# A change to a kernel

A Trainium2 kernel in raw Bass. Each change is traced through the code before it is run; then its result is given, and at the end why.

## The inputs

From the reference program:

~~~python
D_MODEL = 2048
BATCH = 1
SEQ = 256
DEPTH = 1
CHUNK = 64
EPS = 1e-6
S5_GROUPS = 32
S5_GROUP_DIM = 16
S5_WIDTH = S5_GROUPS * S5_GROUP_DIM
S5_STATE = 64
S5_DT_MIN = 1e-3
S5_DT_MAX = 1e-1
HG_HEADS = 6
HG_DK = 128
HG_DV = 128
HG_KEY_WIDTH = HG_HEADS * HG_DK
HG_WIDTH = HG_HEADS * HG_DV
ML_HEADS = 4
ML_DH = 192
ML_WIDTH = ML_HEADS * ML_DH
ML_CONV = 4
MIX_WIDTH = S5_WIDTH + HG_WIDTH + ML_WIDTH
N_BRANCH = 3
FFN_DIM = 5632
FFN_CONV = 3
IN_WIDTHS = (S5_WIDTH,
             HG_KEY_WIDTH, HG_KEY_WIDTH,
             HG_WIDTH, HG_WIDTH,
             ML_WIDTH, ML_WIDTH, ML_WIDTH,
             ML_HEADS, ML_HEADS,
             N_BRANCH * D_MODEL)
IN_TOTAL = 12040
_first_inputs = first_inputs
_narrow_inputs = first_inputs
MLA_HEADS = 8
Q_LORA = 512
KV_LORA = 512
QK_NOPE = 128
QK_ROPE = 64
V_DIM = 128
ROPE_THETA = 10000.0
Q_BLOCK = 128
DIL_HEADS = 8
DIL_DIM = 128
DIL_PATTERNS = ((128, 1), (512, 4), (2048, 16))
DIL_BLOCK = 64
N_BRANCH_2 = 2
def setup_inputs(seed=0):
    out = dict(first_inputs(seed))
    for name, value in second_inputs(seed + 1).items():
        if name != "x":
            out[name + "_2"] = value
    return out
def setup_inputs(seed=0):
    import zlib
    import numpy as np
    out = dict(_drawn_inputs(seed))
    spreads = {}
    factors = {'g_mix_2': 8.0,
     'b_gate_2': 8.0,
     'g_cq_2': 8.0,
     'w_uq_2': 8.0,
     'g_ckv_2': 8.0,
     'w_ukv_2': 6.286,
     'g_q_nope_2': 8.0,
     'g_q_rope_2': 8.0,
     'g_k_nope_2': 8.0,
     'g_k_rope_2': 8.0,
     'g_q_dil_2': 64.0,
     'g_k_dil_2': 64.0,
     'w_o_mla_2': 6.285,
     'g_ffn_2': 29.765}
    for name, (base, spread) in spreads.items():
        noise = np.random.default_rng([zlib.crc32(name.encode()), seed]).standard_normal(out[name].shape)
        drawn = base * np.exp(spread * noise) if base else spread * noise
        out[name] = __import__('jax').numpy.asarray(drawn.astype(out[name].dtype))
    for name, factor in factors.items():
        out[name] = (out[name] * factor).astype(out[name].dtype)
    return out
~~~

## The kernel

This version passes the check below. Parts that the changes do not touch are left out, as marked.

~~~python
from contextlib import ExitStack
import numpy as np
import concourse.bass as bass
from concourse import mybir
F32 = mybir.dt.float32
R32 = mybir.dt.float32r
I32 = mybir.dt.int32
ALU = mybir.AluOpType
ACT = mybir.ActivationFunctionType
AX = mybir.AxisListType
P = 128
T = 256
# ... lines 13 to 16 left out
RING = 4
UNIT = KT * P
# ... lines 19 to 28 left out
FF = 5632
FF_TILES = FF // P
DOWN = FF_TILES // 4
# ... lines 32 to 60 left out
class Count:
# ... lines 62 to 69 left out
    def enter(self, i, per):
        self.base, self.k, self.i, self.per = self.base + self.k, 0, i, per
    def leave(self, rounds):
        assert self.k == self.per, (self.k, self.per)
        self.base, self.k, self.i, self.per = self.base + self.per * rounds, 0, None, 0
class Units:
    def __init__(self, landed, rounded, lowered, consumed, drained):
        self.pos = 0
        self.landed, self.rounded, self.lowered, self.consumed, self.drained = (
            [Count(s) for s in sems] for sems in (landed, rounded, lowered, consumed, drained))
    def next(self, drained=True, split=False):
        s = self.pos % RING
        self.pos += 1
        self.landed[s].add(16)
        before, free = self.consumed[s].value(), self.drained[s].value()
        self.consumed[s].add()
        if split:
            self.rounded[s].add()
            self.lowered[s].add()
        if drained:
            self.drained[s].add()
        return s, self.landed[s].value(), before, self.consumed[s].value(), free
    def enter(self, i, turns=1, drained=1, split=0):
        self.turns = turns
        for counts, per in ((self.landed, 16), (self.rounded, split), (self.lowered, split),
                            (self.consumed, 1), (self.drained, drained)):
            for c in counts:
                c.enter(i, per * turns)
    def leave(self, n):
        self.pos += (n - 1) * self.turns * RING
        for c in self.landed + self.rounded + self.lowered + self.consumed + self.drained:
            c.leave(n)
    def skip(self, n, drained=True, split=False):
        for _ in range(n):
            self.next(drained, split)
    def token_flags(self, odd):
        return [(q < 2) == odd for q in range(RING)]
    def token_banks(self, odd):
        return [(self.pos + q) % RING for q, kept in enumerate(self.token_flags(odd)) if kept]
    def skip_tokens(self, groups):
        for g in range(groups):
            for kept in self.token_flags(g % 2 == 1):
                self.next(kept, True)
    def all_drained(self):
        return [(c.sem, c.value()) for c in self.drained]
def build(nc, t, out):
    with ExitStack() as ctx:
        def sb(name, shape, dt=F32):
            return ctx.enter_context(nc.sbuf_tensor(name, shape, dt))
        def alias(name, base, shape, at=0):
            return nc.alloc_sbuf_tensor_at(name, shape, R32, offset=base + at * T * 4)
        ring = sb("ring", [P, RING, UNIT])
        ring_base = nc.sbuf_base - RING * UNIT * 4
        xT = sb("xT", [P, KT, T])
        hT = sb("hT", [P, KT, T])
        hT_base = nc.sbuf_base - KT * T * 4
        vec = sb("vec", [P, VCOLS])
        cst = sb("cst", [P, 3, P])
        pick = sb("pick", [P, 3, 2 * HEADS - 1])
        w_if = sb("w_if", [P, KT, 8])
        ones = sb("ones", [P, P])
        acol = sb("acol", [P, TB, ML])
        lb = sb("lb", [P, 4, HG])
        s5c = sb("s5c", [P, 16, S5_STATES])
        s5p = sb("s5p", [P, S5_STEPS, 2, S5_STATES])
        small = sb("small", [P, 2, 8])
        xms = sb("xms", [P, T])
        xrs = sb("xrs", [P, T])
        xtmp = sb("xtmp", [P, T])
        ARENA = nc.sbuf_bytes_remaining // 4 // 16 * 16
        arena = sb("arena", [P, ARENA])
        arena_base = nc.sbuf_base - ARENA * 4
        def tiles(at, n):
            assert at + n * T <= ARENA, (at + n * T, ARENA)
            return arena[:, at:at + n * T].rearrange("p (k t) -> p k t", t=T)
        w_low = alias("w_low", ring_base, [P, RING, UNIT])
        w_high = alias("w_high", arena_base, [P, RING, UNIT], 94)
        h_low = alias("h_low", hT_base, [P, KT, T])
        mix_high, mix_low = (alias(f"mix_{n}", arena_base, [P, KT, T], a) for n, a in (("high", 46), ("low", 62)))
        in2_early = alias("in2_early", hT_base, [P, 8, 2, T])
        in2_mid = alias("in2_mid", arena_base, [P, 3, 2, T], 88)
        in2_next = alias("in2_next", arena_base, [P, 1, 2, T], 126)
        in2_late = alias("in2_late", arena_base, [P, KT - LATE, 2, T], 44)
        in2 = [part[:, k] for part, n in ((in2_early, 8), (in2_mid, 3), (in2_next, 1), (in2_late, KT - LATE))
               for k in range(n)]
        in2_high, in2_low = [x[:, 0] for x in in2], [x[:, 1] for x in in2]
# ... lines 156 to 161 stand in the diff
        VN = arena[:, 34 * T:46 * T].rearrange("p (b h c) -> p b h c", b=TB, c=P)
        G = tiles(46 * T, 48)
        W = 94 * T
        CA, QH, KH = tiles(78 * T, 6), tiles(W + 6 * T, 6), tiles(W + 12 * T, 6)
        rows = arena[0:ML, W + 18 * T:W + 24 * T].rearrange("p (k t) -> p k t", t=T)
        MB, TH = tiles(W + 24 * T, 4), tiles(W + 28 * T, 4)
        PM = arena[:, 78 * T:84 * T].rearrange("p (h c) -> p h c", h=ML)
        HH, MSQ = CA, QH
        HK, HPR, HX1 = tiles(W, 6), tiles(W + 6 * T, 6), tiles(W + 12 * T, 6)
        HX0, HF, HQ = MT[:, CX0:CX0 + 6], MT[:, F0:F0 + 6], MT[:, Q0:Q0 + 6]
        PD = tiles(W + 18 * T, 6)
        PO = arena[:, W + 24 * T:W + 27 * T].rearrange("p (h c) -> p h c", h=HG)
        hmask = arena[:, W + 32 * T:W + 36 * T].bitcast(I32).rearrange("p (l c) -> p l c", l=8)
        HO, HSQ = HX1, HX0
        SR = tiles(W, S5_STATES)
        SI = tiles(OG0 * T, S5_STATES)
        turn_c, turn_s = tiles(W + 16 * T, 4), tiles(W + 20 * T, 4)
        tmp_r, tmp_i = tiles(W + 24 * T, 4), tiles(W + 28 * T, 4)
        GA = tiles(W + 32 * T, 4)
        powers = arena[:, 90 * T:94 * T].rearrange("p (j n a) -> p j n a", j=4, a=S5_SIDE)
        ACTS = tiles(0, FF_TILES)
        cv = tiles(126 * T, 4)
        sum2, square2 = arena[:, 128 * T:129 * T], arena[:, 129 * T:130 * T]
        final_rs, mix2_rs = arena[:, 52 * T:53 * T], arena[:, 53 * T:54 * T]
        P2 = tiles(0, 26)
        VD = arena[:, 26 * T:34 * T].rearrange("p (b h c) -> p b h c", b=TB, c=P)
        G2 = tiles(34 * T, 32)
        QN, QR, KN = tiles(66 * T, 8), tiles(74 * T, 4), tiles(78 * T, 8)
        VM = arena[:, 86 * T:94 * T].rearrange("p (b h c) -> p b h c", b=TB, c=P)
        LSQ, LMS, LRS = tiles(78 * T, 4), tiles(82 * T, 1), tiles(83 * T, 1)
        SQ, MS, RS = tiles(94 * T, 8), tiles(102 * T, 8), tiles(110 * T, 8)
        band = tiles(118 * T, 6)
        CQ, CKV, KR = P2[:, 0:4], P2[:, 4:8], P2[:, 8:10]
        QD, KD = P2[:, 10:18], P2[:, 18:26]
        OA = P2[:, 0:8]
        ES = [SQ[:, 0:2], SQ[:, 2:4]]
        PS = [SQ[:, 4:6], SQ[:, 6:8]]
        BS = [MS[:, 0:2], MS[:, 2:4]]
        bank = [ctx.enter_context(nc.psum_tensor(f"bank{i}", [P, 2, T], F32)) for i in range(8)]
        bank_row = [b[:].rearrange("p a t -> p (a t)") for b in bank]
        def sem(name):
            return ctx.enter_context(nc.semaphore(name))
        landed = [sem(f"unit_landed{s}") for s in range(RING)]
        rounded = [sem(f"unit_rounded{s}") for s in range(RING)]
        lowered = [sem(f"unit_lowered{s}") for s in range(RING)]
        consumed = [sem(f"unit_consumed{s}") for s in range(RING)]
        drained = [sem(f"bank_drained{s}") for s in range(RING)]
        x_landed = [sem(f"x_landed{g}") for g in range(4)]
        gain_landed, vec_landed, cst_landed = sem("mix_norm_landed"), sem("vec_landed"), sem("cst_landed")
        start_rounded, start_lowered = sem("start_rounded"), sem("start_lowered")
        start_squared, start_summed = sem("start_squared"), sem("start_squares_summed")
        factor_turned, mix_done, h_normed = sem("token_factor_turned"), sem("mix_function_done"), sem("h_normalised")
        hmask_landed, band_landed, x_stored = sem("hmask_landed"), sem("band_landed"), sem("x_stored")
        ones_set = sem("ones_set")
        dve_chain, act_chain = sem("dve_chain"), sem("act_chain")
        norm_squared, norm_summed = sem("norm_squared"), sem("norm_summed")
        norm_mean, norm_rooted, norm_done = sem("norm_mean"), sem("norm_rooted"), sem("norm_done")
        norm_rows, norm_spread = sem("norm_rows_ready"), sem("norm_rows_spread")
        conv_ready, conv_act, qk_ready = sem("ml_conv_ready"), sem("ml_conv_act"), sem("ml_qk_ready")
        if_summed, rows_abs, rows_log, rows_ready, rows_thr = (sem("ml_if_summed"), sem("ml_rows_abs"),
                                                               sem("ml_rows_log"), sem("ml_rows_ready"),
                                                               sem("ml_rows_threshold"))
        cast_done, cast_taken = sem("ml_broadcast_done"), sem("ml_broadcast_taken")
        ml_scored, ml_arg, ml_exp, ml_p = sem("ml_scored"), sem("ml_arg"), sem("ml_exp"), sem("ml_p")
        ml_den_taken = sem("ml_den_taken")
        ml_den, ml_rden, ml_num, ml_h = sem("ml_den"), sem("ml_rden"), sem("ml_num"), sem("ml_h")
        ml_done = sem("ml_done")
        hg_x, hg_scored, hg_taken, hg_out, hg_kept = (sem("hg_x"), sem("hg_scored"), sem("hg_taken"),
                                                      sem("hg_out"), sem("hg_kept"))
        hg_done = sem("hg_done")
        lb_arg, lb_exp = sem("hg_bound_arg"), sem("hg_bound_exp")
        s5_arg, s5_fn = sem("s5_arg"), sem("s5_function")
        s5_fed, s5_in, s5_states = sem("s5_fed"), sem("s5_input_kept"), sem("s5_states")
        s5_scaled, s5_tabled = sem("s5_input_scaled"), sem("s5_turns_made")
        s5_pre, s5_gelu = sem("s5_pre"), sem("s5_gelu")
        s5_gate, s5_done = sem("s5_gate"), sem("s5_done")
        silu_pair, ff_done, conv_made = sem("silu_pair"), sem("ff_act_done"), sem("ff_conv_made")
        x_normed, gains_made = sem("x_normalised"), sem("mix2_gains_made")
        raw_squared2, raw_summed2 = sem("raw_squared_with_gain"), sem("raw_squares_with_gain_summed")
        merged_rounded, merged_lowered = sem("merged_rounded"), sem("merged_lowered")
        raw_rounded, raw_lowered = sem("raw_rounded"), sem("raw_lowered")
# ... lines 243 to 245 left out
        down_drained = [sem(f"down_drained{b}") for b in range(2)]
# ... lines 247 to 263 left out
        X_NORM = dict(src=xT, ms=xms, rs=xrs, groups=[None], n=D)
# ... lines 265 to 286 left out
        def _(sp):
            units = Units(landed, rounded, lowered, consumed, drained)
            gains = VAT["mix_norm"] + KT
            def load_x(g):
                sp.dma_start(xT[:, 4 * g:4 * g + 4], t["xT"][:, 4 * g:4 * g + 4]).then_inc(x_landed[g], 16)
# ... lines 292 to 296 left out
            def stream(src, rounds, cols=UNIT):
                with sp.Fori(0, rounds) as i:
                    units.enter(i, drained=0)
                    for j in range(RING):
                        load(src[i * RING + j], cols)
                units.leave(rounds)
# ... lines 303 to 355 left out
            for a, b in stores:
                sp.wait_ge(down_drained[0], 1 + KT // 2 + (b + 1) // 2)
                if b > a + 1 or b % 2 == 0:
                    sp.wait_ge(down_drained[1], 1 + KT // 2 + b // 2)
                sp.dma_start(out[:, a:b], xT[:, a:b]).then_inc(x_stored, 16)
            sp.wait_ge(x_stored, 16 * len(stores))
        @block.tensor
        def _(pe):
            units = Units(landed, rounded, lowered, consumed, drained)
            down_free = [Count(s) for s in down_drained]
# ... lines 366 to 368 left out
            def mm(o, lhsT, rhs, first=True, last=True):
                return nc.tensor.matmul(o, lhsT, rhs, start=first, stop=last)
# ... lines 371 to 386 left out
            def rounds(n, body):
                with pe.Fori(0, n) as i:
                    units.enter(i)
                    for j in range(RING):
                        unit(body)
                units.leave(n)
            def rounds_split(n, body):
                with pe.Fori(0, n) as i:
                    units.enter(i, split=1)
                    for j in range(RING):
                        unit_split(body)
                units.leave(n)
            def mm3(o, s, c, high, low, first, last):
                c = slice(c * P, (c + 1) * P)
                mm(o, w_high[:, s, c], high, first, False)
                mm(o, w_high[:, s, c], low, False, False)
                return mm(o, w_low[:, s, c], high, False, last)
            def each(x):
                return [x[:, k] for k in range(KT)]
            def project_split(high, low, waits=None, at=0):
                def body(s):
                    for k in range(KT):
                        if waits:
                            waits(k)
                        last = mm3(bank[at + s][:, 0], s, k, high[k], low[k], k == 0, k == KT - 1)
# ... lines 412 to 427 left out
            def tokens(odd, high, low):
                banks = units.token_banks(odd)
                for s in banks:
                    pe.wait_ge(drained[s], units.drained[s].value())
                for q, kept in enumerate(units.token_flags(odd)):
                    s, _, _, _, _ = units.next(kept, True)
                    pe.wait_ge(lowered[s], units.lowered[s].value())
                    for b in range(TB):
                        o, tok = bank_row[banks[b]], slice(b * P, (b + 1) * P)
                        for j in range(4):
                            k, c = 4 * q + j, slice(512 * j, 512 * (j + 1))
                            mm(o, high[k][:, tok], w_high[:, s, c], k == 0, False)
                            mm(o, high[k][:, tok], w_low[:, s, c], False, False)
                            last = mm(o, low[k][:, tok], w_high[:, s, c], False, k == KT - 1)
                    last.then_inc(consumed[s], 1)
            def drained_all():
                for s, n in units.all_drained():
                    pe.wait_ge(s, n)
            raws = [0]
            def raw_unit(high, low, second=False):
                n = raws[0]
                raws[0] += 1
                def waits(k):
                    pe.wait_ge(raw_lowered, KT * n + k + 1)
                unit_split(project_split(high, low, waits))
                pe.wait_ge(raw_summed, (KT - 1) * raws[0])
                mm(bank[4][:, 0], ones[:], xms[:]).then_inc(norm_summed, 1)
                norm[0] += 1
                if second:
                    pe.wait_ge(raw_summed2, KT - 1)
                    mm(bank[5][:, 0], ones[:], sum2).then_inc(norm_summed, 1)
                    norm[0] += 1
            other_sums = [0]
            def sum_squares():
                n = NORMS[norm[0]]
                norm[0] += 1
                other_sums[0] += 1
                pe.wait_ge(norm_squared, other_sums[0])
                if "rows" in n:
                    parts = [x for parts in n["groups"] for x in parts]
                    for k, (one, sq) in enumerate(parts):
                        last = mm(bank[4][0:HEADS, 0], one, sq, k == 0, k == len(parts) - 1)
                    last.then_inc(norm_summed, 1)
                    return
                for g, parts in enumerate(n["groups"]):
                    for k, (one, sq) in enumerate(parts):
                        last = mm(bank[4 + g // 2][:, g % 2], one, sq, k == 0, k == len(parts) - 1)
                last.then_inc(norm_summed, 1)
            casts = [0]
            def spread_rows():
                rows_ = NORMS[norm[0] - 1]["rows"]
                casts[0] += 1
                pe.wait_ge(norm_rows, casts[0])
                for h in range(rows_):
                    last = mm(bank[4 + h // 2][:, h % 2], spread(h, rows_), xrs[0:rows_])
                last.then_inc(norm_spread, 1)
            def rows_back():
                pe.wait_ge(norm_done, norm[0])
            def banks_back():
                pe.wait_ge(norm_mean, norm[0])
            def turn_factor():
                for b in range(TB):
                    c = slice(b * ML, (b + 1) * ML)
                    last = mm(bank[RING + 1][:, 1, c], xrs[0:ML, b * P:(b + 1) * P], ident[0:ML, 0:ML])
                last.then_inc(factor_turned, 1)
            def down(m):
                pe.wait_ge(acts_lowered, SPLIT_UP * (m + 1))
                with pe.Fori(0, 8) as i:
                    units.enter(i, turns=2, drained=0, split=1)
                    for c in down_free:
                        c.enter(i, 1)
                    for b in range(2):
                        pe.wait_ge(down_drained[b], down_free[b].value())
                        down_free[b].add()
                        for q in range(4):
                            s, _, _, _, _ = units.next(False, split=True)
                            pe.wait_ge(lowered[s], units.lowered[s].value())
                            for k in range(DOWN):
                                n = q * DOWN + k
                                if n == SPLIT_UP:
# ... lines 508 to 515 stand in the diff
                    c.leave(8)
            mix_highs, mix_lows = each(mix_high), each(mix_low)
            unit_split(project_split(mix_highs, mix_lows, lambda k: pe.wait_ge(start_lowered, k + 1), at=RING))
            for j in range(1, RING):
                unit_split(project_split(mix_highs, mix_lows, at=RING))
                if j == 2:
                    norm[0] += 1
                    pe.wait_ge(ones_set, 1)
                    pe.wait_ge(start_summed, 1)
                    for k in range(4):
                        last = mm(bank[RING][:, 1], ones[:], hT[:, k], k == 0, k == 3)
                    last.then_inc(norm_summed, 1)
            for j in range(RING):
                unit_split(project_split(mix_highs, mix_lows), bank_used=False)
            unit_split(project_split(mix_highs, mix_lows))
            pe.wait_ge(cst_landed, 48)
            pe.wait_ge(norm_done, 1)
            turn_factor()
            unit_split(project_split(mix_highs, mix_lows))
            for g in range(3):
                tokens(g % 2 == 1, mix_highs, mix_lows)
            rounds_split(6, project_split(mix_highs, mix_lows))
            pe.wait_ge(h_normed, KT)
            for g in range(2):
                for k in range(KT):
                    last = mm(bank[7][0:ML, g], w_if[:, k, g * ML:(g + 1) * ML], hT[:, k], k == 0, k == KT - 1)
            last.then_inc(if_summed, 1)
            pe.wait_ge(conv_act, 1)
            for part in range(2):
                s = take()
                if part:
                    pe.wait_ge(qk_ready, 1)
                for h in range(ML):
                    for o, q0, q1, e in PIECES[h]:
                        for n, (k, _, _, _) in enumerate(PIECES[h]):
                            c = (2 * h + n) * ML_DH + e
                            last = mm(bank[4 + o // 2][q0:q1, o % 2], ring[:, s, c:c + q1 - q0], CA[:, k],
                                      n == 0, n == 1)
                last.then_inc(consumed[s], 1)
                unit(project)
            unit(project)
            pe.wait_ge(rows_ready, 1)
            pe.wait_ge(qk_ready, 2)
            for b in range(TB):
                mm(bank[4][:, 0, b * ML:(b + 1) * ML], rows[:, 2, b * P:(b + 1) * P], ident[0:ML, 0:ML])
            for h in range(ML):
                last = mm(bank[5 + h // 2][:, h % 2], spread(h, ML), rows[:, 3])
            last.then_inc(cast_done, 1)
            unit(project)
            pe.wait_ge(rows_thr, 1)
            pe.wait_ge(cast_taken, 1)
            for h in range(ML):
                last = mm(bank[5 + h // 2][:, h % 2], spread(h, ML), rows[:, 5])
            last.then_inc(cast_done, 1)
            unit(project)
            pe.wait_ge(cast_taken, 2)
            for h in range(ML):
                for b in range(TB):
                    for n, (k, p0, p1, _) in enumerate(PIECES[h]):
                        last = mm(bank[4 + h][:, b, b * P:T], KH[p0:p1, k, b * P:(b + 1) * P],
                                  QH[p0:p1, k, b * P:T], n == 0, n == 1)
                last.then_inc(ml_scored, 1)
            unit(project)
            unit(project)
            pe.wait_ge(ml_p, ML)
            for h in range(ML):
                mm(bank[4 + h // 2][:, h % 2], ones[:], PM[:, h, 0:T], True, False)
                last = mm(bank[4 + h // 2][:, h % 2, P:T], ones[:], PM[:, h, T:T + P], False, True)
            last.then_inc(ml_den, 1)
            unit(project)
            pe.wait_ge(ml_den_taken, 1)
            vals = VN[:, :, 6:12].rearrange("p b h c -> p b (h c)")
            for h in range(ML):
                for k, p0, p1, e in PIECES[h]:
                    c = h * ML_DH + e
                    mm(bank[4 + k // 2][p0:p1, k % 2], vals[:, 0, c:c + p1 - p0], PM[:, h, 0:T], True, False)
                    last = mm(bank[4 + k // 2][p0:p1, k % 2, P:T], vals[:, 1, c:c + p1 - p0],
                              PM[:, h, T:T + P], False, True)
            last.then_inc(ml_num, 1)
# ... lines 595 to 601 left out
            for lvl in range(9):
# ... lines 603 to 606 left out
                for h in range(HG):
                    if lvl == 8:
                        last = mm(bank_row[4 + h // 4][:, h % 4 * P:(h % 4 + 1) * P], X[:, h, 0:P], X[:, h, P:T])
                    else:
                        for b in range(TB):
                            c = slice(b * P, (b + 1) * P)
# ... lines 613 to 631 left out
            for f in range(S5_TILES):
                if f % 2 == 0:
                    s = take()
                for part in range(2):
                    c = (2 * part + f % 2) * P
                    for n in range(4):
                        r = slice(S5_ROWS * n, S5_ROWS * (n + 1))
# ... lines 639 to 681 left out
            for b in range(2):
                pe.wait_ge(down_drained[b], 1 + KT // 2)
# ... lines 684 to 732 left out
            def scores(h):
                if h >= 2:
                    pe.wait_ge(at_exp, h - 1)
                for b in range(TB):
                    c = slice(b * P, (b + 1) * P)
                    if h < HEADS:
                        r = slice(32 * (h % 4), 32 * (h % 4) + 32)
# ... lines 740 to 783 left out
        def _(act):
            units = Units(landed, rounded, lowered, consumed, drained)
            chain = Count(act_chain)
            norm = [0]
            A = nc.scalar.activation
            def link(ins):
                ins.then_inc(act_chain, 1)
                chain.add()
                act.wait_ge(act_chain, chain.value())
# ... lines 793 to 796 left out
            def rounds(n, body, split=0):
                with act.Fori(0, n) as i:
                    units.enter(i)
                    if split:
                        ahead.enter(i, drained=0, split=1)
# ... lines 802 to 805 left out
                units.leave(n)
                if split:
                    ahead.leave(n)
            ahead = Units(landed, rounded, lowered, consumed, drained)
            def round_weights(cols):
                s, there, _, _, _ = ahead.next(False, split=True)
                act.wait_ge(landed[s], there)
                A(w_high[:, s, 0:cols], ring[:, s, 0:cols], ACT.Copy).then_inc(rounded[s], 1)
            def round_rounds(n, cols):
                with act.Fori(0, n) as i:
                    ahead.enter(i, drained=0, split=1)
                    for j in range(RING):
                        round_weights(cols)
                ahead.leave(n)
# ... lines 820 to 829 left out
            def round_merged(n, high, whole):
                s, _, _, _, free = units.next()
                act.wait_ge(drained[s], free + 1)
                A(high[:, bass.ds(n, 1)], whole[:, bass.ds(n, 1)], ACT.Copy).then_inc(merged_rounded, 1)
            def merge(high, whole):
                with act.Fori(0, 3) as i:
                    units.enter(i)
                    for j in range(RING):
                        round_merged(i * RING + j, high, whole)
                units.leave(3)
# ... lines 840 to 845 left out
            def square_raw(n):
                if n >= 2:
                    act.wait_ge(raw_summed, (KT - 1) * raws[0] + max(n - 2, 1))
                A(squares[n % 2][:], xT[:, n], ACT.Square).then_inc(raw_squared, 1)
            def round_raw(gain):
                norm[0] += 1
                for n in range(KT):
# ... lines 853 to 855 left out
                    A(up_high[:, n], xT[:, n], ACT.Copy, scale=v(gain, n)).then_inc(raw_rounded, 1)
                    square_raw(n)
                raws[0] += 1
            def round_down_raw():
                def high(n):
                    A(in2_high[n], xT[:, n], ACT.Copy, scale=s5c[:, 0, n:n + 1]).then_inc(raw_rounded, 1)
                act.wait_ge(gains_made, 1)
                for n in range(KT):
# ... lines 864 to 870 left out
                    act.wait_ge(down_drained[n % 2], 1 + n // 2 + 1)
# ... lines 872 to 876 left out
                    A(square2 if n else sum2, xT[:, n], ACT.Square, scale=v("final_norm", n)).then_inc(raw_squared2, 1)
# ... lines 878 to 897 left out
            for g in range(4):
                act.wait_ge(x_landed[g], 16)
                for k in range(4 * g, 4 * g + 4):
                    A(mix_high[:, k], xT[:, k], ACT.Copy, scale=v("mix_norm", k)).then_inc(start_rounded, 1)
                if g == 0:
                    round_weights(UNIT)
            for g in range(4):
                if g % 2 == 0:
                    round_weights(UNIT)
                c = slice(4 * g, 4 * g + 4)
                A(hT[:, c], xT[:, c], ACT.Square).then_inc(start_squared, 1)
# ... lines 909 to 935 left out
            def applied(at, n, function):
                with act.Fori(0, n) as i:
                    units.enter(i)
                    ahead.enter(i, drained=0, split=1)
                    for j in range(RING):
                        round_weights(UNIT)
                        apply(bass.ds(i * RING + (at + j), 1), function)
                units.leave(n)
                ahead.leave(n)
# ... lines 945 to 950 left out
            def gates(at, n):
                def body(s, m):
                    if isinstance(m, int):
                        return A(G[:, at + m], bank[s][:, 0], ACT.Sigmoid)
                    return A(G[:, bass.ds(m + at, 1)], bank[s][:, 0:1], ACT.Sigmoid)
# ... lines 956 to 1035 left out
            def round_act(n):
                A(acts_high[:, bass.ds(n, 1)], ACTS[:, bass.ds(n, 1)], ACT.Copy).then_inc(acts_rounded, 1)
# ... lines 1038 to 1055 left out
            def pair_rounds(first, n, late, convolved):
                with act.Fori(0, n) as i:
                    units.enter(i)
                    ahead.enter(i, drained=0, split=1)
                    acts.enter(i, 2)
                    convs.enter(i, 2 if convolved else 0)
                    pair_round(i + first, [UNIT] * RING, late, convolved)
                units.leave(n)
                ahead.leave(n)
                acts.leave(n)
                convs.leave(n)
            def feed_forward(convolved):
# ... lines 1068 to 1072 left out
                last = FF_TILES - 2
                pair_round(21, [UNIT] * 2 + [DOWN * P] * 2, (False, False), convolved)
                act.wait_ge(consumed[(units.pos - 1) % RING], units.consumed[(units.pos - 1) % RING].value())
                A(acts_high[:, SPLIT_UP:last], ACTS[:, SPLIT_UP:last], ACT.Copy).then_inc(acts_rounded, 1)
                act.wait_ge(ff_done, acts.value())
                A(acts_high[:, last:], ACTS[:, last:], ACT.Copy).then_inc(acts_rounded, 1)
# ... lines 1079 to 1159 left out
        def _(dve):
            V = nc.vector
            units = Units(landed, rounded, lowered, consumed, drained)
            chain = Count(dve_chain)
            norm = [0]
            M, ADD, SUB, MAX, MIN = ALU.mult, ALU.add, ALU.subtract, ALU.max, ALU.min
            def link(ins):
                ins.then_inc(dve_chain, 1)
                chain.add()
                dve.wait_ge(dve_chain, chain.value())
            def stt(o, a, s, b, op0=M, op1=M, **kw):
                return V.scalar_tensor_tensor(out=o, in0=a, scalar=s, in1=b, op0=op0, op1=op1, **kw)
            def tt(o, a, b, op=M):
                return V.tensor_tensor(o, a, b, op)
            ahead = Units(landed, rounded, lowered, consumed, drained)
            def lower_weights(cols):
                s, _, _, _, _ = ahead.next(False, split=True)
                dve.wait_ge(rounded[s], ahead.rounded[s].value())
                tt(w_low[:, s, 0:cols], ring[:, s, 0:cols], w_high[:, s, 0:cols].bitcast(F32), SUB)\
# ... lines 1179 to 1224 left out
            for b in range(2):
                V.memset(small[:, b], 0.0).then_inc(down_drained[b], 1)
            for k in range(KT):
                dve.wait_ge(start_rounded, k + 1)
                stt(mix_low[:, k], xT[:, k], v("mix_norm", k), mix_high[:, k].bitcast(F32), M, SUB)\
# ... lines 1230 to 1341 left out
            for u in range(MIX):
# ... lines 1343 to 1366 left out
                if u >= MIX - KT:
                    k = u - (MIX - KT)
                    stt(hT[:, k], xT[:, k], v("mix_norm", k), xrs[:]).then_inc(h_normed, 1)
# ... lines 1370 to 1481 left out
            with dve.Fori(0, S5_TILES) as i:
                chain.enter(i, 5 + 6 + 1 + 5)
                four = bass.ds(i * 4, 4)
# ... lines 1485 to 1504 left out
                for n in range(4):
                    m = mag[:, bass.ds(i * 4 + n, 1)].broadcast_to([P, T])
                    one = bass.ds(i * 4 + n, 1)
# ... lines 1508 to 1516 left out
            chain.leave(S5_TILES)
# ... lines 1518 to 1522 left out
            last.then_inc(s5_pre, 1)
            units.skip(1)
            units.next(False)
            dve.wait_ge(s5_gate, 1)
            tt(MT[:, U0:U0 + 4], MT[:, U0:U0 + 4], GA).then_inc(s5_done, 1)
            units.skip(1)
            def looped(n, per, body):
                with dve.Fori(0, n) as i:
                    units.enter(i)
                    chain.enter(i, per)
                    body(i)
                units.leave(n)
                chain.leave(n)
            def gated(parts):
                def body(i):
                    for j in range(RING):
                        s, _, _, there, _ = units.next()
                        if i is None and j >= RING - AHEAD:
                            lower_weights(UNIT)
                        dve.wait_ge(consumed[s], there)
                        n = (3 if i is None else i) * RING + j
                        o = parts[0][0][:, bass.ds(n + parts[0][1], 1)]
                        tmp = xtmp[:].rearrange("p (k t) -> p k t", k=1)
                        for m, (g, at, b, half) in enumerate(parts):
                            x = bank[b + s][:, half:half + 1]
                            gate = g[:, bass.ds(n + at, 1)]
                            if m == 0:
                                link(tt(o, gate, x))
                            else:
                                link(tt(tmp, gate, x))
                                last = tt(o, o, tmp, ADD)
                                if m < len(parts) - 1:
                                    link(last)
                        last.then_inc(drained[s], 1)
                return body
            raws = [0]
            def lower_raw(n, high, low, gain):
                dve.wait_ge(raw_rounded, KT * raws[0] + n + 1)
                stt(low, xT[:, n], gain, high.bitcast(F32), M, SUB).then_inc(raw_lowered, 1)
            def sum_raw(n):
                if n == 0:
                    return
                dve.wait_ge(raw_squared, KT * raws[0] + n + 1)
                if n > 1:
                    dve.wait_ge(raw_summed, (KT - 1) * raws[0] + n - 1)
                tt(xms[:], squares[0][:] if n == 1 else xms[:], squares[n % 2][:], ADD).then_inc(raw_summed, 1)
            def residual_raw(gain):
                for n in range(KT):
                    s, _, _, there, free = units.next()
                    lower_weights(UNIT)
                    dve.wait_ge(consumed[s], there)
                    tt(xT[:, n], xT[:, n], bank[s][:, 0], ADD).then_inc(drained[s], 1)
                    if n:
                        lower_raw(n - 1, up_high[:, n - 1], h_low[:, n - 1], v(gain, n - 1))
                        sum_raw(n - 1)
                    if n == KT - 1:
                        dve.wait_ge(drained[s], free + 1)
                lower_raw(KT - 1, up_high[:, KT - 1], h_low[:, KT - 1], v(gain, KT - 1))
                sum_raw(KT - 1)
                raws[0] += 1
            def raw_root():
                rs = reciprocal_root()
                V.tensor_copy(xtmp[:, 0:1], rs[:, 0:1]).then_inc(norm_done, 1)
                dve.wait_ge(norm_done, norm[0])
            def sum_raw2(n):
                if n:
                    dve.wait_ge(raw_squared2, n + 1)
                    if n > 1:
                        dve.wait_ge(raw_summed2, n - 1)
                    tt(sum2, sum2, square2, ADD).then_inc(raw_summed2, 1)
            def down_raw():
                def low(n):
                    lower_raw(n, in2_high[n], in2_low[n], s5c[:, 0, n:n + 1])
                for n in range(KT):
                    b = n % 2
                    for q in range(4):
                        s, _, _, there, _ = units.next(False)
                        lower_weights(DOWN * P if 4 * n + q + AHEAD < 4 * KT else UNIT)
                        if n == KT - 1 and q == 1:
# ... lines 1602 to 1608 stand in the diff
                    sum_raw2(n)
                raws[0] += 1
            def down(after):
                def turn(i, cols):
                    for b in range(2):
                        for q in range(4):
                            s, _, _, there, _ = units.next(False)
                            if cols[4 * b + q]:
# ... lines 1617 to 1630 stand in the diff
                looped(3, (2 * len(parts) - 2) * RING, body)
                ahead.skip(units.pos + RING - ahead.pos, False)
                body(None)
            merge([(G, 0, 0, 0), (G, 16, 0, 1), (G, 32, 4, 0)])
            c2, c3 = VAT["final_norm"], VAT["g_mix"]
            tt(s5c[:, 0], vec[:, c2:c2 + KT], vec[:, c3:c3 + KT]).then_inc(gains_made, 1)
            residual_raw("ffn_norm")
            pairs, convs, acts = Count(silu_pair), Count(conv_made), Count(acts_rounded)
            def convolved(n, half, o, s):
                def w(c):
                    return vec[:, bass.ds(n * 4 + (VAT["ffn_conv"] + c), 1)]
                x = xtmp[:]
                tt(x, bank[s][:, 0], xrs[:]).then_inc(drained[s], 1)
                dve.wait_ge(drained[s], units.drained[s].value())
                link(V.tensor_scalar(o, x, w(2), w(3), M, ADD))
                link(stt(o[:, 1:], x[:, 0:T - 1], w(1), o[:, 1:], M, ADD))
                last = stt(o[:, 2:], x[:, 0:T - 2], w(0), o[:, 2:], M, ADD)
                if half == 0:
                    last.then_inc(conv_made, 1)
                    convs.add()
                    dve.wait_ge(conv_made, convs.value())
                else:
                    link(last)
            def scaled(n, half, o, s):
                tt(o, bank[s][:, 0], xrs[:]).then_inc(drained[s], 1)
                if half:
                    dve.wait_ge(drained[s], units.drained[s].value())
            def pair_round(i, cols, made, first=False):
                for j in range(2):
                    for half in range(2):
                        s, _, _, there, _ = units.next()
                        lower_weights(cols[2 * j + half])
                        if first and 2 * j + half == 0:
                            raw_root()
                        dve.wait_ge(consumed[s], there)
                        made(i * RING + (2 * j + half), half, cv[:, 2 * j + half], s)
                    pairs.add()
                    dve.wait_ge(silu_pair, pairs.value())
                    tt(ACTS[:, bass.ds(i * 2 + j, 1)], cv[:, 2 * j:2 * j + 1], cv[:, 2 * j + 1:2 * j + 2])\
                        .then_inc(ff_done, 1)
            def feed_forward(made, links):
                acts.add(SPLIT_UP)
                pair_round(0, [UNIT] * RING, made, first=True)
                with dve.Fori(0, 20) as i:
                    units.enter(i)
                    ahead.enter(i, drained=0, split=1)
                    chain.enter(i, links)
                    pairs.enter(i, 2)
                    convs.enter(i, 2 if made is convolved else 0)
                    pair_round(i + 1, [UNIT] * RING, made)
                units.leave(20)
                ahead.leave(20)
                chain.leave(20)
                pairs.leave(20)
                convs.leave(20)
                pair_round(21, [UNIT] * 2 + [DOWN * P] * 2, made)
                for part in (slice(SPLIT_UP, FF_TILES - 2), slice(FF_TILES - 2, FF_TILES)):
                    acts.add()
                    dve.wait_ge(acts_rounded, acts.value())
                    tt(acts_low[:, part], ACTS[:, part], acts_high[:, part].bitcast(F32), SUB)\
                        .then_inc(last_acts_lowered, 1)
            feed_forward(convolved, 10)
            dve.wait_ge(gains_made, 1)
            down_raw()
            base = units.pos
            lower_weights(UNIT)
            norm[0] += 1
            dve.wait_ge(norm_summed, norm[0])
            V.tensor_scalar(xms[:], bank[4][:, 0], 1.0 / D, EPS, M, ADD).then_inc(norm_mean, 1)
            lower_weights(UNIT)
            dve.wait_ge(norm_rooted, norm[0])
            refine(xms[:], xrs[:], xtmp[:], to=final_rs)
            V.tensor_copy(xtmp[:, 0:1], final_rs[:, 0:1]).then_inc(norm_done, 1)
            norm[0] += 1
            dve.wait_ge(norm_summed, norm[0])
            link(tt(xms[:], final_rs, final_rs))
            link(stt(xms[:], bank[5][:, 0], 1.0 / D, xms[:], M, M))
            V.tensor_scalar(xms[:], xms[:], EPS, None, ADD).then_inc(norm_mean, 1)
            lower_weights(UNIT)
# ... lines 1710 to 1714 left out
            for u in range(IN2):
# ... lines 1716 to 1720 left out
                if 6 <= u < 6 + KT:
                    k = u - 6
                    stt(xT[:, k], xT[:, k], v("final_norm", k), final_rs).then_inc(x_normed, 1)
# ... lines 1724 to 1731 left out
            for k in range(KT):
                stt(hT[:, k], xT[:, k], v("g_mix", k), mix2_rs).then_inc(h_normed, 1)
# ... lines 1734 to 1800 left out
        def _(pool):
# ... lines 1802 to 1805 left out
            def lower_merged(high, low, whole):
                with pool.Fori(0, KT) as i:
                    merged.enter(i, 1)
                    merged.add()
                    pool.wait_ge(merged_rounded, merged.value())
                    c = bass.ds(i, 1)
                    lower(low[:, c], whole[:, c], high[:, c]).then_inc(merged_lowered, 1)
                merged.leave(KT)
            def lower_acts():
                with pool.Fori(0, SPLIT_UP) as i:
                    acts.enter(i, 1)
                    acts.add()
                    pool.wait_ge(acts_rounded, acts.value())
                    c = bass.ds(i, 1)
                    lower(acts_low[:, c], ACTS[:, c], acts_high[:, c]).then_inc(acts_lowered, 1)
                acts.leave(SPLIT_UP)
                acts.add(2)
            def lower_weights():
                s, _, _, _, _ = ahead.next(False, split=True)
                pool.wait_ge(rounded[s], ahead.rounded[s].value())
                lower(w_low[:, s], ring[:, s], w_high[:, s]).then_inc(lowered[s], 1)
# ... lines 1827 to 1860 left out
def host_layout(g):
# ... lines 1862 to 1889 left out
    swap = np.stack([np.arange(FF_TILES), FF_TILES + np.arange(FF_TILES)], axis=1).ravel()
# ... lines 1891 to 1915 left out
    taps = np.concatenate([g["ffn_conv_w"][0], g["ffn_conv_b"]], axis=0).reshape(4, 2 * FF_TILES, P)
# ... lines 1917 to 1936 left out
    a["xT"] = np.ascontiguousarray(g["x"][0].T.reshape(KT, P, T).transpose(1, 0, 2))
# ... lines 1938 to 1968 left out
~~~

## The check

Each version is built for the chip and then run in the instruction-level simulator with its race detector on. The run must end, and the outputs must be finite and agree with the reference within bounds. A version can fail by a data race, a semaphore race, a deadlock, NaN or inf, wrong values, a read of memory that it has not written, or a refusal by the build. The simulator fills memory that was never written with NaN and refuses most reads of bytes that still belong to an earlier tile. The race detector takes semaphore waits and drains, with what follows from them, as order. Queue order serves between TensorE's matmuls and transposes, except in the row-tile case below; on another engine it does not order a compute instruction's write after an earlier compute instruction's read, whatever the distance. It also counts as data races, when nothing orders them, two engines on one PSUM bank and 32-partition quadrant, reads included; two matmuls from different row tiles of one tiling mode into one bank and quadrant; and two Pool instructions in which different Q7 cores both read or both write the same 16 partitions, the cores being counted from each operand's start partition. A wait on an engine's compute instruction covers its earlier compute instructions. Most reads of SBUF or PSUM bytes last written under another tensor's name are refused, padding included.

## Change 1, to the kernel above

~~~diff
--- before.py
+++ after.py
@@ -156,6 +156,7 @@
         out_high, out_low = (alias(f"out_{n}", arena_base, [P, KT, T], a) for n, a in (("high", 28), ("low", 46)))
         out2_high, out2_low = (alias(f"out2_{n}", arena_base, [P, KT, T], a) for n, a in (("high", 18), ("low", 34)))
         up_high = alias("up_high", arena_base, [P, KT, T], 78)
+        acts_both = alias("acts_both", arena_base, [P, 2, FF_TILES, T], 0)
         acts_low = alias("acts_low", arena_base, [P, FF_TILES, T], 0)
         acts_high = alias("acts_high", arena_base, [P, FF_TILES, T], 44)
         MT = tiles(0, M_TILES)
@@ -508,8 +509,9 @@
                                     pe.wait_ge(last_acts_lowered, 2 * m + 1)
                                 if n == FF_TILES - 2:
                                     pe.wait_ge(last_acts_lowered, 2 * m + 2)
-                                last = mm3(bank[4 + b][:, 0], s, k, acts_high[:, n], acts_low[:, n],
-                                           n == 0, n == FF_TILES - 1)
+                                c = slice(k * P, (k + 1) * P)
+                                mm(bank[4 + b][:], w_high[:, s, c], acts_both[:, :, n], n == 0, False)
+                                last = mm(bank[4 + b][:, 1], w_low[:, s, c], acts_high[:, n], False, n == FF_TILES - 1)
                             last.then_inc(consumed[s], 1)
                 units.leave(8)
                 for c in down_free:
@@ -1602,7 +1604,8 @@
                             for k in range(LATE, KT - 1):
                                 low(k)
                     dve.wait_ge(consumed[s], there)
-                    tt(xT[:, n], xT[:, n], bank[4 + b][:, 0], ADD).then_inc(down_drained[b], 1)
+                    link(tt(xT[:, n], xT[:, n], bank[4 + b][:, 0], ADD))
+                    tt(xT[:, n], xT[:, n], bank[4 + b][:, 1], ADD).then_inc(down_drained[b], 1)
                     if n < LATE or n == KT - 1:
                         low(n)
                     sum_raw(n)
@@ -1617,14 +1620,17 @@
                                 lower_weights(cols[4 * b + q])
                         dve.wait_ge(consumed[s], there)
                         n = i * 2 + b
-                        tt(xT[:, bass.ds(n, 1)], xT[:, bass.ds(n, 1)], bank[4 + b][:, 0:1], ADD)\
-                            .then_inc(down_drained[b], 1)
+                        x = xT[:, bass.ds(n, 1)]
+                        link(tt(x, x, bank[4 + b][:, 0:1], ADD))
+                        tt(x, x, bank[4 + b][:, 1:2], ADD).then_inc(down_drained[b], 1)
                 with dve.Fori(0, 7) as i:
                     units.enter(i, turns=2, drained=0)
                     ahead.enter(i, turns=2, drained=0, split=1)
+                    chain.enter(i, 2)
                     turn(i, [DOWN * P] * 8)
                 units.leave(7)
                 ahead.leave(7)
+                chain.leave(7)
                 turn(7, [DOWN * P] * 6 + [after] * AHEAD)
             def merge(parts):
                 body = gated(parts)
~~~

### Trace

1. The hunks, in order.
 - Hunk 1 adds the alias `acts_both`, R32, `[P, 2, FF_TILES, T]`, at arena tile 0, so it covers tiles 0..87. `acts_low` (tiles 0..43) and `acts_high` (44..87) stay.
 - Hunk 2, PE `down`: the three `mm3` matmuls into `bank[4 + b][:, 0]` become two. One is 512 columns wide over the whole bank from `acts_both[:, :, n]`. The other goes into half 1 with `w_low` and `acts_high`.
 - Hunk 3, DVE `down_raw`: the residual add becomes two adds, the first through `link` (`dve_chain`), the second carrying `down_drained[b]`.
 - Hunk 4, DVE `down`: the same split, with `chain.enter(i, 2)` and `chain.leave(7)` around the Fori.

2. Addresses of the new operand. Plane 0 of `acts_both` starts at tile 0 and tile n of it is tile n of the arena, the bytes of `acts_low[:, n]`. Plane 1 starts 44 tiles later, the bytes of `acts_high[:, n]`. For n = 0 the planes are tiles 0 and 44; for n = 22, tiles 22 and 66; for n = 43, tiles 43 and 87. `w_high` begins at tile 94, so nothing reaches it. The alias adds no space.

3. Arithmetic. Half 0 receives `w_high * low`. Half 1 receives `w_high * high` and then `w_low * high`. Their sum is the same three products that `mm3` gave. The slice c = k*128..(k+1)*128 is what `mm3` computed itself. The loop over q = 0..3 and k = 0..10 gives n = 0..43.

4. Is the wide matmul legal? `[P, 2, T]` is 2 × 256 = 512 fp32 columns, 2048 bytes, exactly one bank. The Trainium skill's PSUM page limits one matmul output to one bank of 512 fp32 columns, which holds. The moving operand has 512 columns in two runs of 256 with a step of 44*256 = 11264 elements between them, below the 16-bit step field's 32768. All partitions come from dim 0.

5. Written-bits. At n == 0 the wide matmul has start=True and clears the bank, then sets bits over all 512 columns. The second matmul, start=False, adds onto columns 256..511. Later wide matmuls add on both halves. Half 0 never gets a stop flag: does that matter? `ml_den` in the passing code ends a group the same way, with a full-width `True, False` and a partial `False, True`, and `last_mm` has no observable effect on the hardware. Nothing found here.

6. Ordering of the bank. PE waits `down_drained[b]` before n = 0. Initial value 1 comes from the memset. Turn 0 of b = 0 needs 1, turn 1 needs 2, and turn 7 of the first down needs 8. The increment now sits on the second DVE add, and `link` before it waits for the first add's completion. Both half reads are therefore complete when PE may overwrite. DVE reads only after `consumed[s]` of the fourth unit, whose increment is on the last matmul; matmuls complete in program order. No conflict on bank 4 or 5.

7. Read-after-write on xT. The first add writes `xT[:, n]`, `link` waits on `dve_chain`, and then the second add reads it. The users of xT (ACT's `down_drained[n % 2]` wait, the stores' wait) count one increment per n as before, now after the final value. Closed by the `then_inc(down_drained[b], 1)` on the second add.

8. Chain counting. In the Fori each trip calls `turn` with b = 0 and 1, so two links; `chain.enter(i, 2)` matches and the assertion `self.k == self.per` gives (2, 2). After 7 trips the base grows by 14. `turn(7, ...)` adds two static links. `down_raw` adds 16 static links. `dve_chain` has one producer in the printed lines, so its count stays consistent. Operands in hunk 4 are `[P, 1, T]` on all three sides, and each add has one PSUM input.

9. Data readiness for plane 0 and plane 1. The first turn waits `acts_lowered >= SPLIT_UP*(m+1)`, then `last_acts_lowered` at n = SPLIT_UP and n = 42. Each lowering reads the high part after `acts_rounded`, so readiness of low implies readiness of high. No data race on either plane.

10. Under which name are these bytes written? The writers are `A(acts_high[:, bass.ds(n, 1)], ...)`, `A(acts_high[:, SPLIT_UP:last], ...)`, `A(acts_high[:, last:], ...)` on ACT; `lower(acts_low[:, c], ...)` on Pool; and `tt(acts_low[:, part], ...)` on DVE. No printed line writes `acts_both`, and the diff turns none of these writes toward it. `alias` calls `alloc_sbuf_tensor_at` with its own name, so `acts_both` is a tensor distinct from the other two.

11. Is there a view relation that would save it? For each tile, `in2_high` and `in2_low` are slices of one allocated tensor, `x[:, 0]` and `x[:, 1]`, so they share a name with a joint read of that tile of `in2`. `acts_low` and `acts_high` are instead separate calls to `alias`. Most reads of bytes last written under another tensor's name are refused by the check.

12. First trip. With m = 0, i = 0, b = 0, q = 0, k = 0, n = 0, the wide matmul reads tile 0, last written as `acts_low` by Pool, and tile 44, last written as `acts_high` by ACT, through the name `acts_both`. Both halves of the operand break the rule. The second matmul reads `acts_high` and `w_low` under their writers' names and would be accepted.

13. Weighing. Arithmetic, bank order, semaphores and chain counts hold. The one fault lies in the first wide matmul of the first `down`. It does not depend on the schedule: no write under `acts_both` ever precedes it. The forecast is a refused read of bytes that still belong to other tensors.

Verdict before the run: it reads memory that it has not written, or goes out of bounds (chance of passing: 6 in 100).

### Result

The version read memory that it had not written, or went out of bounds.

~~~text
RuntimeError: Attempt to read data for sbuf tensor acts_both_63 (id: 37) accessed memory that's potentially conflicting with
  - acts_low_64 (line 120, 
~~~

## Trying a fix

Steps 10 to 12 found this fault: `acts_both_63` (id 37) is the name the wide matmul reads, and `acts_low_64` owns conflicting bytes; the message is cut after "line 120". Both planes must be written through `acts_both`, so `acts_low` and `acts_high` become its slices.

~~~diff
--- before.py
+++ after.py
@@ -158,6 +158,5 @@
         up_high = alias("up_high", arena_base, [P, KT, T], 78)
         acts_both = alias("acts_both", arena_base, [P, 2, FF_TILES, T], 0)
-        acts_low = alias("acts_low", arena_base, [P, FF_TILES, T], 0)
-        acts_high = alias("acts_high", arena_base, [P, FF_TILES, T], 44)
+        acts_low, acts_high = acts_both[:, 0], acts_both[:, 1]
         MT = tiles(0, M_TILES)
         VN = arena[:, 34 * T:46 * T].rearrange("p (b h c) -> p b h c", b=TB, c=P)
~~~

Every printed write of either plane now carries the name `acts_both`, at the same addresses and with the same waits. Slicing a slice and `bitcast` already work for `in2_high`. Space and counts are unchanged. The risks are a left-out use that needs a tensor rather than a slice, and a check that treats the 44-tile step between planes as one range, which would meet tiles not yet lowered. Both seem small. Chance of passing: 86 in 100.

The patched version passed the check.

The pass confirms that both planes may be read through `acts_both` and that the wide matmul and the linked adds meet the check; the patched version was not run on a chip. The patch only quiets the check: addresses, instructions and waits stay the same, and nothing is given up. The forecast's "Every printed write of either plane" is too wide: the products still reach tiles 0..43 through `ACTS`, under the arena's name.

## Why change 1 failed

The rule that decides the case stands in the check: most reads of bytes last written under another tensor's name are refused. Before the change each matmul of `mm3` read one buffer under its writer's name, so the rule held. With slices of one tensor, the last writers and the reader share a name. By the code, a chip would read the intended bytes in both versions, since addresses and waits are equal; only the checker objects.

The trace in hindsight. Steps 10 to 12 decided it. Step 10's list of writers leaves out the earlier write of tiles 0..43 through `ACTS`; the lowering overwrites it, so the last writer's name is as the trace says. Step 13 places the fault in the first wide matmul alone; every wide matmul of `down` reads its planes under the wrong name, and the first is only where the check meets it. The patched version keeps the wide matmul, the missing stop on half 0 and the two linked adds, so its pass settles the doubts of steps 4 to 8 under the simulator. The failing run stopped before it could test them fully.

To carry over. When a change reads existing buffers through a new alias, check under which tensor name each byte was last written; equal addresses and correct waits do not satisfy this check, while views cut from one tensor do, if the last writes go through them too.
